# Transformer block with two attention kinds and Strassen-Winograd projections in split FP32

A Trainium2 kernel in Tile, and a series of changes to it. Each change is traced through the code, then its result is given.

Python generators yield operations for PE, DVE, ACT, Pool and SP, and `schedule` plays them against a modelled clock, so the order in which `issue` calls `op.fn()` becomes the program order. Input and output projections run as lists of products in `program`, mostly the seven Winograd products, with each operand split into a high F32R part and a remainder and accumulated in PSUM halves of 256 columns. Attention runs beside them in the spare PSUM banks 5, 6 and 7: even groups weight keys through a reversed running sum, odd groups through a softmax with a bias. Keys in `done`, together with `buffer`, `take` and their releases, decide when a generator may go on. Semaphores between engines are generated from the accesses in code order, and the results go to `out` by DMA.

## The inputs

The reference program's inputs, by name, type and shape:

~~~text
x: float32 [1, 512, 2048]
norm_g: float32 [1, 2048]
w_in: float32 [1, 2048, 8192]
q_norm_g: float32 [1, 128]
k_norm_g: float32 [1, 128]
rel_bias: float32 [1, 8, 320]
w_out: float32 [1, 2048, 2048]
~~~

## The kernel

This version passes the check below. Parts that the changes do not touch are left out, as marked.

~~~python
import heapq
from contextlib import ExitStack
import concourse.bass as bass
import concourse.tile as tile
from concourse import mybir
from concourse._compat import with_exitstack
F32 = mybir.dt.float32
F32R = mybir.dt.float32r
BF16 = mybir.dt.bfloat16
AF = mybir.ActivationFunctionType
ALU = mybir.AluOpType
PSUM = bass.MemoryType.PSUM
P = 128
S = 512
D = 2048
NT = S // P
NK = D // P
HD = 128
NH = 8
NG = 8
REL_CLIP = 256
CHUNK = 64
EPS = 1e-6
NEG_BIG = -1e30
SCALE = HD ** -0.5
TABLES = "natural_log_exp_and_others"
H = 256
NP = 7
NU = 4 * NG
NR = 4
NJ = 8
WINOGRAD = (("A11", "B11", 0), ("A12", "B21", 1), ("s3", "T3", 2), ("A22", "T4", 7), ("s1", "T1", 3),
            ("s4", "B22", 6), ("s2", "T2", 4))
LAST = tuple(WINOGRAD[i] for i in (0, 1, 2, 6, 4, 5, 3))
END = tuple(WINOGRAD[i] for i in (0, 6, 2, 4, 1, 5, 3))
FIRST = tuple(WINOGRAD[i] for i in (0, 1, 6, 2, 4, 3, 5))
BOTH = (("A11", "B1", 1), ("A21", "B1", 7), ("A12", "B2", 1), ("A22", "B2", 7))
PLAIN = (("A1", "B11", 1), ("A2", "B21", 1), ("A2", "B22", 6), ("A1", "B12", 6))
ALONE = {1: 0, 6: 1, 7: 2, 5: 3}, {1: 0, 7: 1, 6: 2, 5: 3}
COVERS = dict(B1=("B11", "B12"), B2=("B21", "B22"))
TWO = {1: (1, 6), 7: (7, 5)}, {1: (1, 7), 6: (6, 5)}
TOKENS = dict(B11=0, B21=1, B22=2, T1=3, T3=4, T2=5, T4=6)
SLOT = dict(A1=0, A11=0, A21=1, s3=1, A2=4, A12=4, A22=5, s1=8, s4=9, s2=12)
PLAIN_STEPS = 8
SPARE = (5, 6, 7)
WARM = 8
@with_exitstack
def trunk_kernel(ctx: ExitStack, tc: tile.TileContext, xT, xn, wi, wqk, wo, ng, qg, kg, rel, out):
    nc = tc.nc
    cp = ctx.enter_context(tc.tile_pool(name="cp", bufs=1))
    wp = ctx.enter_context(tc.tile_pool(name="wp", bufs=1))
    ps = ctx.enter_context(tc.tile_pool(name="ps", bufs=1, space=PSUM))
    dp = ctx.enter_context(tc.tile_pool(name="dp", bufs=1, space=bass.MemoryType.DRAM))
    ctx.enter_context(tc.manual_schedule())
    act, dve, pe, sp, pool = nc.scalar, nc.vector, nc.tensor, nc.sync, nc.gpsimd
    def single(shape, name, dt=F32):
        return cp.tile(shape, dt, tag=name, name=name)
    def tmp(shape, tag, name, dt=F32, bufs=1):
        return wp.tile(shape, dt, tag=tag, name=name, bufs=bufs)
# ... lines 60 to 70 left out
    R = single([P, S], "R")
    never = single([P, P], "never")
    banks = ps.tile([P, 8, S], F32, tag="banks", name="banks")
    halves = banks.rearrange("p a (b c) -> p (a b) c", c=H)
    mixd = [dp.tile([P, S], F32, tag=f"mixd{i}", name=f"mixd{i}") for i in range(2 * NG)]
    sp.dma_start(ng_t, ng)
    clock = [0.0]
    events, ready, waiting = [], dict(PE=[], DVE=[], ACT=[], POOL=[], SP=[]), []
    busy = dict.fromkeys(ready, 0.0)
    held = dict.fromkeys(ready, 0.0)
    dma_free = [0.0]
    count = [0]
    done = set()
    def later(t, fn):
        count[0] += 1
        heapq.heappush(events, (t, count[0], fn))
    class Op:
        def __init__(self, engine, cost, fn, due=None, lag=0.0, quick=False):
            self.engine, self.cost, self.fn, self.lag, self.quick = engine, cost, fn, lag, quick
            self.due = due if callable(due) else (lambda d=clock[0] + LATE if due is None else due: d)
            self.hold = False
    LATE = 5.0
    RATE, LANDING = 290e3, 2.4
    def DV(w, fn, due=None, n=1):
        return Op("DVE", (0.075 + 1.04e-3 * w) * n, fn, due)
    def AC(w, fn, due=None, n=1):
        return Op("ACT", (0.085 + 0.85e-3 * w) * n, fn, due)
    def STT(w, fn, due=None):
        return Op("DVE", 0.13 + 1.04e-3 * w, fn, due)
    def M(cost, fn):
        return Op("PE", cost, fn, 0.0)
    def G(cost, fn, due=None):
        return Op("POOL", cost, fn, due)
    def L_(nbytes, fn, due=None):
        return Op("SP", 0.47, fn, due, lag=nbytes)
    def advance(gen, rank):
        r = next(gen, None)
        if r is None:
            return
        if isinstance(r, Op):
            wait = 0.06 if r.engine != "PE" else 1.4 if position[0] < at_step[step_of[NU-4, 0]] else 0.6
            later(clock[0] + wait, lambda: ready[r.engine].append((r, gen, rank, count[0])))
        else:
            waiting.append((rank, r, gen))
    def spawn(gen, rank=(0,)):
        advance(gen, rank)
    def issue(engine, op):
        op.fn()
        busy[engine] = clock[0] + op.cost
        if op.lag:
            dma_free[0] = max(dma_free[0], clock[0] + op.cost) + op.lag / RATE
            return busy[engine] if op.quick else dma_free[0] + LANDING
        return busy[engine] + (0.17 if engine == "PE" else 0.1)
    def schedule(next_product):
        while True:
            while True:
                go_on = False
                for w in sorted(waiting, key=lambda w: w[0]):
                    if w in waiting and w[1]():
                        waiting.remove(w)
                        advance(w[2], w[0])
                        go_on = True
                if not go_on:
                    break
            for e in ready:
                if busy[e] > clock[0] + 1e-9:
                    continue
                if ready[e]:
                    k = min(ready[e], key=lambda k: (k[0].due(), k[3]))
                    if clock[0] < held[e] - 1e-9 and k[0].due() > clock[0] + 1.5:
                        continue
                    ready[e].remove(k)
# ... lines 143 to 164 left out
    NS = len(steps_)
    def chunk(u):
        g, kind = u // 4, u % 4
        return (16 if g % 2 else 0) + kind * 4 + g // 2
    def rows(n):
        u, r = steps_[n]
        if u < NU:
            return (wi[chunk(u), h + r // 2, :, r % 2 * 2:r % 2 * 2 + 2, :] for h in (0, 2))
        q, i, h = u - NU, r // 2, r % 2
        return (wo[2 * i + k, q, :, h, :].rearrange("p (a b) -> p a b", b=H) for k in (1, 0))
    program = []
    at_step = {}
    def put(n, a, names):
        at_step.setdefault(n, len(program))
        program.extend((n, x, a) for x in names)
    def plain(u, r):
        return u < 2 or u == NU and r < PLAIN_STEPS
    def alone(u):
        return plain(u, (NR if u < NU else NJ) - 1)
    for n, (u, r) in enumerate(steps_):
        names = (BOTH if u < NU else PLAIN) if plain(u, r) else LAST if r == (NR if u < NU else NJ) - 1 else FIRST if u > NU and r == 0 else WINOGRAD
        if n == 0:
            for kk in range(2):
                put(n, 0, [x + ((kk,),) for x in names])
        elif u < NU:
            put(n, 0, names)
        elif u == NU + 3 and r > NJ - 3:
            if r == NJ - 1:
                for a in range(2):
                    for x in END if a else LAST:
                        for n_ in (n - 1, n):
                            put(n_, a, (x,))
        elif r in (0, NJ - 1):
            for a in range(2):
                put(n, a, names)
        else:
            for x in names:
                for a in range(2):
                    put(n, a, (x,))
    at_part, last_use, last_half = {}, {}, {}
    def wide(x):
        return x[1] in COVERS or x[0] in ("A1", "A2")
    def filled(u, x):
        if wide(x):
            return TWO[u >= NU][x[2]]
        return (4, 5) if x[0] == "s2" and not (u == NU and PLAIN_STEPS) else (x[2],)
# ... lines 211 to 215 left out
    having = [[n for n in range(NS) if (n, p_) in at_part] for p_ in range(2)]
    step_of = {s_: n for n, s_ in enumerate(steps_)}
    blocks = [1 if steps_[n][0] >= NU or len(x) > 3 else 2 for n, x, a in program]
    takes = [(0.71 if wide(x) else 0.37) * b_ for (n, x, a), b_ in zip(program, blocks)]
    begins = [0.0]
    for t_ in takes:
        begins.append(begins[-1] + t_)
    position = [0]
    def need(k, before=0.0):
        return lambda: clock[0] + begins[k] - begins[position[0]] - before
    wt_, whl = {}, {}
    def load(n, i, kk=None):
        if n not in wt_:
            wt_[n] = tmp([P, 14 * P], "wt", f"wt{n}", bufs=3)
        x = slice(0, 2) if kk is None else slice(kk, kk + 1)
        sp.dma_start(wt_[n][:, 2 * i * H:2 * (i + 1) * H].rearrange("p (a b) -> p a b", b=H)[:, x, :], list(rows(n))[i][:, x, :])
        if i and kk != 0:
            done.add(("loading", n))
    def some(x, first, *steps):
        v = x[:, first * P:(first + 1) * P]
        return bass.AP(tensor=v.tensor, offset=v.offset, ap=[v.ap[0]] + [[d * P, 2] for d in steps] + [[1, P]])
    def step_weights(n):
# ... lines 238 to 240 left out
        if n < 2:
# ... lines 242 to 246 left out
            return
        def both():
            for i in range(2):
                load(n, i)
# ... lines 251 to 255 left out
    def landed_half(n, k, i, kk):
        at_ = dma_free[0] + LANDING
        later(at_, lambda: None)
        yield lambda: clock[0] >= at_ - 1e-9
        yield from split(n, 0, k, i, kk)
    def sums(n, k0, k1):
        t = wt_[n]
        yield DV(512, lambda: dve.tensor_tensor(out=some(t, 8, -7, 2), in0=some(t, 5, -5, 2), in1=some(t, 1, 0, 2), op=ALU.add),
                need(k0, 4))
        spawn(split(n, 0, k0), (0, n))
        yield DV(256, lambda: dve.tensor_tensor(out=some(t, 12, 1), in0=some(t, 8, 2), in1=some(t, 0, 2), op=ALU.add), need(k1, 4))
        yield DV(256, lambda: dve.tensor_tensor(out=some(t, 9, 2), in0=some(t, 12, 1), in1=some(t, 4, 2), op=ALU.add), need(k1, 3.5))
        yield from split(n, 1, k1)
    def split(n, part, k, piece=None, kk=None):
# ... lines 270 to 275 left out
        yield lambda: ((i < 1 or ("hi", having[part][i - 1], part) in done)
                       and (i < 2 or position[0] > last_use[having[part][i - 2], part]))
        def hi():
            if (n, part) not in whl:
                whl[n, part] = tmp([P, 2, w], f"w{part}", f"w{part}_{n}", F32R, bufs=2)
                done.add(("hi", n, part))
            act.copy(whl[n, part][:, 0, c], t)
        yield AC(c.stop - c.start, hi, need(k, 2.6))
        h, l = whl[n, part][:, 0, :], whl[n, part][:, 1, :]
        yield DV(c.stop - c.start, lambda: dve.tensor_tensor(out=l[:, c], in0=t, in1=h[:, c].bitcast(F32), op=ALU.subtract),
                 need(k, 0.5))
        for x in (2,) if part else (0, 1) if piece is None else (piece,):
            done.add(("w", n, x) if kk is None else ("w", n, x, kk))
        if part or all(("w", n, x) in done or all(("w", n, x, y) in done for y in range(2)) for x in range(2)):
            done.add(("split", n, part))
    def weights(n, name, kk=None):
# ... lines 292 to 294 left out
        if kk is None:
            if name in ("A1", "A2"):
                return x[:, :, a * P:(a + 4) * P]
            if d == 1:
                return x[:, :, a * P:(a + 2) * P]
            v = x[:, :, a * P:(a + 1) * P]
            return bass.AP(tensor=v.tensor, offset=v.offset, ap=list(v.ap[:2]) + [[d * P, 2], [1, P]])
        a = (a + kk * d) * P
        return x[:, :, a:a + P]
    X = {}
    XB, xb_tiles, staged = {}, {}, {}
    STAGE = "qk", "qk", "cq", "ck", "cv", "cg"
    HOME = "cq", "ck", "qk", "cq", "cv", "cg", "cq", "qk"
    SUMS = "qk", "qk", "qk", "qk", "qk", "ck", "qk", "ck"
    XB_HOME = ("L", "bias") + ("wth",) * 3 + ("wtl",) * 3
    def xb(j):
        tag, i = XB_HOME[j], XB_HOME[:j].count(XB_HOME[j])
        if tag not in xb_tiles:
            shape = [P, S] if j < 2 else [P, 13, P]
            xb_tiles[tag] = tmp(shape, tag, f"xb{tag}", F32R)
        t = xb_tiles[tag] if j < 2 else xb_tiles[tag].rearrange("p a b -> p (a b)")[:, i * S:(i + 1) * S]
        XB[j] = t.rearrange("p (a b) -> p a b", b=H)
        return t[:, :H], t[:, H:]
    def activations(j, mixed):
        if mixed:
            g = j // 2 * 2
            yield lambda: (("store", g, j % 2) in done and ("store", g + 1, j % 2) in done
                           and position[0] > at_step[step_of[NU - 1, j // 2]] + 6)
            yield lambda: ("scores", 2 * NG - 1) in done if HOME[j] == "qk" else emptied(HOME[j], NG - 1)
            k = at_step[step_of[NU, j]]
            kt, dt = at_step[step_of[NU + plain(NU, j), j]], 0
        else:
            k = at_step[step_of[0, j // 2]] + (len(BOTH) if j == 1 else 0)
            kt, dt = (at_step[step_of[0, 3]], 8) if j < 2 else (at_step[step_of[2, 0]], 4) if j < 4 else (at_step[step_of[2, j // 2]], 0)
        lot = ("stage", HOME[j] if mixed else j % 6)
        yield lambda: lot not in done
        done.add(lot)
        if mixed:
            if HOME[j] == "qk" and "qk" not in staged:
                staged["qk"] = tmp([P, 2, 4 * H], "qk", "xm")
            r = staged["qk"][:, 0, :] if HOME[j] == "qk" else tmp([P, 4 * H], HOME[j], f"x{j}{mixed}")
        elif STAGE[j % 6] == "qk":
            if "x" not in staged:
                staged["x"] = tmp([P, 2, 4 * H], "qk", "xq")
            r = staged["x"][:, j % 2, :]
        else:
            r = tmp([P, 4 * H], STAGE[j % 6], f"x{j}")
        X[j] = wp.tile([P, 2, 7, H], F32R, tag=f"x{j}", name=f"x{j}", bufs=1)
        h, l = X[j][:, 0], X[j][:, 1]
        f = lambda x: x.rearrange("p a b -> p (a b)")
        a, b = (mixd[NJ + j], mixd[j]) if mixed else (xT[:, j, :], xT[:, j + NJ, :])
        queue, engine = (act, "ACT") if j == 0 and not mixed else (sp, "SP")
        first = lambda: queue.dma_start(r.rearrange("p (a b) -> p a b", b=H)[:, 0:4:3, :], a.rearrange("p (a b) -> p a b", b=H))
        second = lambda: queue.dma_start(r[:, H:3 * H], b)
        one = ("B11",), f(h[:, :1]), f(l[:, :1])
        spawn(raw(j, mixed, Op(engine, 0.47, first, need(k, 10), lag=P * 2048), r, k,
                  [(0, 1) + one] + ([(3, 4, ("B12",)) + ((f(h[:, 6:]), f(l[:, 6:])) if not mixed else (None, None))] if not mixed or plain(NU, j) else []), j, not mixed, kt, dt), (0, 0, j))
        spawn(raw(j, mixed, Op(engine, 0.47, second, need(k + 2 * mixed, 9), lag=P * 2048), r, k + 2,
                  [(1, 3, ("B21", "B22"), f(h[:, 1:3]), f(l[:, 1:3]))], j + NJ, not mixed, kt, dt), (0, 0, j))
        yield lambda: all(("scaled", j, i, mixed) in done for i in (j, j + NJ))
        if mixed:
            lot_t = ("sums", "qk") if SUMS[j] == "qk" else ("stage", SUMS[j])
            yield lambda: lot_t not in done and ("scores", 2 * NG - 1) in done
            done.add(lot_t)
            if SUMS[j] == "qk" and "qk" not in staged:
                staged["qk"] = tmp([P, 2, 4 * H], "qk", "xm")
            t = staged["qk"][:, 1, :] if SUMS[j] == "qk" else tmp([P, 4 * H], SUMS[j], f"xt{j}{mixed}")
            two = lambda x: x.rearrange("p (a b) -> p a b", b=H)
            yield DV(512, lambda: dve.tensor_tensor(out=two(t[:, :2 * H]), in0=r[:, None, 3 * H:].to_broadcast([P, 2, H]),
                                                   in1=two(r)[:, 0:3:2, :], op=ALU.subtract), need(kt, dt + 4))
            yield DV(256, lambda: dve.tensor_tensor(out=t[:, 2 * H:3 * H], in0=t[:, :H], in1=r[:, 2 * H:3 * H], op=ALU.subtract), need(kt, dt + 4))
            yield DV(256, lambda: dve.tensor_tensor(out=t[:, 3 * H:], in0=t[:, 2 * H:3 * H], in1=r[:, H:2 * H], op=ALU.add), need(kt, dt + 4))
        else:
            tag = ("v", "wth", "wtl")[j % 3]
            yield lambda: ("sums", tag) not in done
            done.add(("sums", tag))
            shape = [P, 2, S] if tag == "v" else [P, 13, P]
            t = tmp(shape, tag, f"xt{j}").rearrange("p a b -> p (a b)")[:, :4 * H]
            q = lambda x, i: x[:, i * H:(i + 1) * H]
            g1, g2 = ng_t[:, j:j + 1], ng_t[:, j + NJ:j + NJ + 1]
            for o, i, g_, b_, op in ((0, 0, g1, q(r, 3), ALU.subtract), (1, 2, g2, q(r, 3), ALU.subtract),
                                     (2, 2, g2, q(t, 0), ALU.subtract), (3, 1, g2, q(t, 2), ALU.add)):
                yield STT(256, lambda: dve.scalar_tensor_tensor(out=q(t, o), in0=q(r, i), scalar=g_, in1=b_, op0=ALU.mult, op1=op,
                                                              reverse1=op == ALU.subtract), need(kt, dt + 4))
        spawn(released(j, lot, mixed), (0, 0, j))
        if not mixed:
            yield lambda: position[0] >= at_step[step_of[1, j // 2]] + len(BOTH)
        yield AC(1024, lambda: act.copy(f(h[:, 3:]), t), need(kt, dt + 2.6))
        yield DV(1024, lambda: dve.tensor_tensor(out=f(l[:, 3:]), in0=t, in1=f(h[:, 3:]).bitcast(F32), op=ALU.subtract), need(kt, dt + 0.5))
        done.update(("x", j, x, mixed) for x in ("T1", "T2", "T3", "T4"))
        done.remove(lot_t if mixed else ("sums", tag))
        names = ("B11", "B21") + (("B12",) if not mixed or plain(NU, j) else ())
        yield lambda: all(("x", j, x, mixed) in done for x in names)
        done.add(("staged", j, mixed))
    def released(j, lot, mixed):
        names = ("B11", "B21") + (("B12",) if not mixed or plain(NU, j) else ())
        yield lambda: all(("x", j, x, mixed) in done for x in names)
        done.remove(lot)
        done.add(("released", j, mixed))
    START = at_step[1]
    def raw(j, mixed, load_, r, k, parts, channels, scaled, kt, dt):
        yield load_
        g_ = ng_t[:, channels:channels + 1] if scaled else None
# ... lines 398 to 403 left out
        done.add(("scaled", j, channels, mixed))
    def raw_split(j, mixed, r, k, gain, x0, x1, names, h, l):
        if h is None:
            last = 2 * NG - 1
# ... lines 408 to 420 left out
        done.update(("x", j, x, mixed) for x in names)
    def three(o, lh, ll, rh, rl, start, stop, early=False, **kw):
        pe.matmul(o, lh, rh, start=start, stop=False, **kw)
        for x, y in ((ll, rh), (lh, rl)) if early else ((lh, rl), (ll, rh)):
            pe.matmul(o, x, y, start=False, stop=stop and (x is ll) != early, **kw)
    def unit_banks(u, a):
        if alone(u):
            return ((0, 1), (2, 3))[u] if u < NU else ((4, 0), (1, 3))[a]
        if a:
            return 3, 5, 6, 7
        b = 4 * (sequence.index(u) - 1) if u < NU else 4
        return [(b + i) % 5 for i in range(4)]
    def place(u, a, half):
        b = unit_banks(u, a)
        half = ALONE[u >= NU][half] if alone(u) else half
        return b[half // 2] * 2 + half % 2
# ... lines 437 to 502 left out
        def after():
            for y in filled(u, program[k][1]):
                if last_half[u, a, y] == k:
                    done.add(("product", u, y, a))
            if last_half[u, a, half] == k:
                if (u, a) not in combining:
                    combining.add((u, a))
                    spawn((copied if alone(u) else ending if u == NU + 3 and a else combine)(u, a), (0, 0))
# ... lines 511 to 524 left out
    def view(u):
        if u < NU:
            return lambda x: x
        return lambda x: x.rearrange("p (b c) -> p b c", c=P) if len(x.shape) == 2 else x.rearrange("p a (b c) -> p a b c", c=P)
    def pair(u, a, x, y):
        i, j = place(u, a, x), place(u, a, y)
        return halves[:, i:j + 1:j - i, :]
    def copied(u, a):
        there = lambda *x: lambda: all(("product", u, y, a) in done for y in x)
        c, t = yield from result(u, a)
        for f, (x, y) in enumerate(((1, 6), (7, 5)) if u < NU else ((1, 7), (6, 5))):
            yield there(x, y)
            yield AC(512, lambda: act.copy(c[f] if u < NU else t[:, f, :], pair(u, a, x, y) if u < NU else banks[:, place(u, a, x) // 2, :]), clock[0] + 1)
            for z in (x, y):
                del holder[place(u, a, z)]
        yield from finish(u, a, t)
# ... lines 541 to 550 left out
    def combine(u, a):
        there = lambda *x: lambda: all(("product", u, y, a) in done for y in x)
        def soon(d, half=None):
            t = clock[0] + d
            k = None if half is None else next_use.get((u, a, place(u, a, half) // 2))
            if k is None:
                return t
            wanted = need(k, 1.0)
            return lambda: min(t, wanted())
        one = lambda x: halves[:, place(u, a, x), :]
        v = view(u)
        tag = "bias" if a else "U"
        def free(*names):
            for x in names:
                del holder[place(u, a, x)]
        def urgent(op):
            op.hold = u >= NU
            return op
# ... lines 569 to 572 left out
        def first():
            x.append(tmp([P, S], tag, "U").rearrange("p (a b) -> p a b", b=H))
            act.copy(x[0], pair(u, a, 0, 1))
# ... lines 576 to 605 left out
            def both_x():
                sub_(w[1], w[1], xf[0][:, 1])
                add_(w[0], w[0], xf[1][:, 0])
# ... lines 609 to 624 left out
    def ending(u, a):
        there = lambda *x: lambda: all(("product", u, y, a) in done for y in x)
        one = lambda x: halves[:, place(u, a, x), :]
        v = view(u)
        def free(*names):
            for x in names:
                del holder[place(u, a, x)]
        def add(o, x, y, op=ALU.add):
            return DV(256, lambda: dve.tensor_tensor(out=o, in0=x, in1=y, op=op), 0.0)
        yield there(0)
        x = []
        def first():
            x.append(tmp([P, S], "bias", "U").rearrange("p (a b) -> p a b", b=H))
            act.copy(x[0][:, 0], one(0))
        yield AC(256, first, 0.0)
        p1, u4 = v(x[0][:, 0]), v(x[0][:, 1])
        free(0)
        c, t = yield from result(u, a)
        xf = xres[a].rearrange("p h (b f c) -> p h b f c", f=2, c=P)
        xf = [xf[:, :, :, f, :] for f in range(2)]
        spawn(apart(c[0][:, 0], p1, xf[0][:, 0], "c11"), (0, 0))
        yield there(4, 5)
        u2, u3 = c[0][:, 1], c[1][:, 0]
        yield add(u2, v(one(4)), p1)
        yield add(u2, v(one(5)), u2)
        free(4, 5)
        yield there(2)
        yield add(u3, v(one(2)), u2, ALU.subtract)
        free(2)
        yield add(c[1][:, 1], u3, xf[1][:, 1])
        spawn(apart(u3, u3, xf[1][:, 0], "c21"), (0, 0))
        yield there(3)
        yield add(c[1][:, 1], v(one(3)), c[1][:, 1])
        yield add(u4, v(one(3)), u2, ALU.subtract)
        free(3)
        yield add(c[0][:, 1], xf[0][:, 1], u4, ALU.subtract)
        yield there(1)
        yield lambda: "c11" in done
        yield add(c[0][:, 0], v(one(1)), c[0][:, 0])
        free(1)
        where = lambda h: out[(2 * h + a) * P:(2 * h + a + 1) * P, (u - NU) * S:(u - NU + 1) * S]
        yield there(6)
        yield add(c[0][:, 1], v(one(6)), c[0][:, 1])
        free(6)
        spawn(stored(lambda: sp.dma_start(where(1), t[:, 1, :])), (0, 0))
        yield there(7)
        yield lambda: "c21" in done
        yield add(c[1][:, 0], v(one(7)), c[1][:, 0])
        free(7)
        yield from stored(lambda: sp.dma_start(where(0), t[:, 0, :]))
    def block(u, c, w):
        yield G(0.8, lambda: pool.tensor_tensor(out=c, in0=w[0], in1=w[1], op=ALU.add), clock[0])
        done.add(("block", u))
    def apart(c, p, x, name):
        yield G(0.75, lambda: pool.tensor_tensor(out=c, in0=p, in1=x, op=ALU.add), clock[0])
        done.add(name)
    def aside(c, x, f):
        yield G(0.75, lambda: pool.tensor_tensor(out=c, in0=c, in1=x, op=ALU.add), clock[0])
        done.add(("aside", f))
    def stored(fn, f=None):
        yield lambda: f is None or ("aside", f) in done
        yield L_(P * 2048, fn, clock[0])
    def residual(u, a, co, h, rows_, qs):
        op = G(1.2, lambda: pool.dma_start(co[:, h, :], xn_rows(rows_)[:, qs], accum_op=ALU.add))
        yield op
        later_ = clock[0] + 5.0
        later(later_, lambda: None)
        yield lambda: clock[0] >= later_ - 1e-9
        yield L_(P * 2048, lambda: sp.dma_start(out[rows_, qs], co[:, h, :]))
        done.add(("stored", u, a, h))
    def xn_rows(rows_):
        return xn[rows_.start // P]
    xres = {}
    def residual_load(a):
        tag = ("v", "qk")[a]
        yield lambda: position[0] >= at_step[step_of[NU + 1, 1]]
        def fn():
            xres[a] = t = tmp([P, 2, S], tag, f"xres{a}")
            for h in range(2):
                sp.dma_start(t[:, h, :], xn[2 * h + a][:, 3 * S:])
        yield Op("SP", 0.94, fn, None, lag=P * 4096)
        done.add(("xres", a))
    def emptied(tag, g):
        n = head(g, 1)
        k = ("cq", "ck", "cv", "cg").index(tag)
        if g < 0:
            return ("released", k + 2, 0) in done
        if k == 0 and g % 2 and ("read", n, 2) not in done:
            return False
        return (("read", n, 0), ("read", n, 1), ("c_v", g), ("store", g, 1))[k] in done
# ... lines 715 to 720 left out
        def newton():
            dve.tensor_tensor(out=w, in0=y, in1=y, op=ALU.mult)
            dve.tensor_tensor(out=w, in0=w, in1=v, op=ALU.mult)
            dve.tensor_scalar(out=w, in0=w, scalar1=-0.5, scalar2=1.5, op0=ALU.mult, op1=ALU.add)
            dve.tensor_tensor(out=y, in0=y, in1=w, op=ALU.mult)
        yield DV(4, newton, n=5)
        done.remove("nwt")
    def x_stats():
        yield lambda: position[0] > 18
        for t in range(NT):
            for i in range(4):
                k, = yield from buffer("W")
                spawn(x_stat(t, i, k), (0, 1))
                yield lambda: ("stat", t, i, "load") in done
    def x_stat(t, i, k):
        x = []
        def fn():
            x.append(tmp([P, S], "W", "xs", bufs=3))
            sp.dma_start(x[0], xn[t][:, i * S:(i + 1) * S])
            done.add(("stat", t, i, "load"))
        yield L_(P * 2048, fn, 45.0 + 0.1 * (4 * t + i))
        x_, = x
        yield AC(512, lambda: act.activation(x_, x_, AF.Square, accum_out=ssx[:, t * 4 + i:t * 4 + i + 1]), 75.0)
        drop("W", k)
        done.add(("stat", t, i))
    def x_rstd():
        yield lambda: all(("stat", t, i) in done for t in range(NT) for i in range(4))
        def fn():
            dve.tensor_reduce(out=vx, in_=ssx.rearrange("p (a b) -> p a b", b=4), axis=mybir.AxisListType.X, op=ALU.add)
            dve.tensor_scalar(out=vx, in0=vx, scalar1=1.0 / D, scalar2=EPS, op0=ALU.mult, op1=ALU.add)
        yield DV(16, fn, 0.0, n=2)
        yield from rsqrt(vx, rstd, NT)
        yield DV(4, lambda: dve.tensor_tensor(out=rstd2, in0=rstd, in1=rstd, op=ALU.mult), 0.0)
        yield DV(4, lambda: dve.tensor_scalar(out=rstds, in0=rstd, scalar1=SCALE, scalar2=None, op0=ALU.mult), 0.0)
        ks = yield from buffer("W", 2)
        o = tmp([P, P], "W", "ones", F32R, bufs=3)
        d = tmp([P, S], "W", "diag", bufs=3)
        yield G(0.3, lambda: pool.memset(o.bitcast(F32), 1.0))
        for t in range(NT):
            yield DV(128, lambda: dve.tensor_scalar(out=d[:, t * P:(t + 1) * P], in0=ident, scalar1=rstd[:, t:t + 1], scalar2=None,
                                                   op0=ALU.mult), 0.0)
        k, = yield from buffer("L")
        h, l = tmp([P, S], "bias", "dh", F32R), tmp([P, S], "L", "dl", F32R)
        yield AC(512, lambda: act.copy(h, d), 0.0)
        yield DV(512, lambda: dve.tensor_tensor(out=l, in0=d, in1=h.bitcast(F32), op=ALU.subtract), 0.0)
        i = yield from take("R")
        def spread():
            pe.matmul(banks[:, i, :], o, h, start=True, stop=False)
            pe.matmul(banks[:, i, :], o, l, start=False, stop=True)
        yield M(0.5, spread)
        drop("L", k)
        for k in ks:
            drop("W", k)
        yield DV(512, lambda: dve.tensor_copy(R, banks[:, i, :]), 0.0)
        give(i)
        done.add("R")
    C = {}
    qk, vv, wt, wT, tm, bias = {}, {}, {}, {}, {}, {}
    owner = {}
    live = dict(L=[], W=[])
    def take(who):
        yield lambda: len(owner) < len(SPARE)
        i = next(i for i in SPARE if i not in owner)
        owner[i] = who
        return i
    def give(i):
        del owner[i]
    def buffer(tag, n=1):
        ring, most = live[tag], dict(L=1, W=3)[tag]
        yield lambda: not any(ring[i] for i in range(len(ring) + n - most) if i >= 0)
        ring += [True] * n
        return [len(ring) - n + i for i in range(n)]
    def drop(tag, i):
        live[tag][i] = False
    def head(g, h):
        return 2 * g + h
    def qk_of(g, h):
        n = head(g, h)
        yield lambda: ("scores", n - 1) in done if n else ("unit", 1) in done and all(("released", j, 0) in done for j in (0, 1, 6, 7))
        if n not in qk:
            qk[n] = tmp([P, 4, S], "qk", f"qk{n}", F32R)
        return qk[n]
    def prep_a(g, kind, h):
        yield lambda: "R" in done and ("unit", 4 * g + kind) in done
        f = C[g, kind][:, h, :]
        if kind:
            yield DV(512, lambda: dve.tensor_tensor(out=f, in0=f, in1=R, op=ALU.mult))
        t = yield from qk_of(g, h)
        yield AC(512, lambda: act.copy(t[:, 2 * kind, :], f))
        yield DV(512, lambda: dve.tensor_tensor(out=t[:, 2 * kind + 1, :], in0=f, in1=t[:, 2 * kind, :].bitcast(F32), op=ALU.subtract))
        done.add(("read", head(g, h), kind))
        done.add(("prep", head(g, h), kind))
    def scores(z, n, b):
        m = P * (b + 1)
        t = qk[n]
        s_ = slice(b * P, (b + 1) * P)
        if b == 0:
            pe.matmul(z[:, :2 * P].rearrange("p (a b) -> p a b", a=2), t[:, 0, s_], t[:, 2:, :m], start=True, stop=False, skip_group_check=True)
            pe.matmul(z[:, :m], t[:, 1, s_], t[:, 2, :m], start=False, stop=True, skip_group_check=True)
            return
        three(z[:, :m], t[:, 0, s_], t[:, 1, s_], t[:, 2, :m], t[:, 3, :m], True, True)
    def score(g, h):
        n = head(g, h)
        yield lambda: all(("prep", n, k) in done for k in range(2)) and (n == 0 or ("scores", n - 1) in done)
        for b in range(NT):
            i = None
            if g % 2 == 0:
                i, = yield from buffer("L")
            else:
                yield lambda: n in bias
            k, = yield from buffer("W")
            z_ = yield from take(("score", n, b))
            w = P * (b + 1)
            L = tmp([P, S], "L", "L")[:, :w] if g % 2 == 0 else None
            W = tmp([P, S], "W", "W", bufs=3)[:, :w]
            yield M(0.05 + 0.35 * w / 256, lambda: scores(banks[:, z_, :], n, b))
            z = banks[:, z_, :w]
            go_on = (n, b, z_, z, L, W, w, i, k) if g % 2 == 0 else (n, b, z_, z, W, w, k)
            spawn((joined if b == 0 else score_a if g % 2 == 0 else score_b)(*go_on), (n, 1))
        done.add(("scores", n))
    def joined(n, b, z_, z, *rest):
        both = banks[:, z_, :2 * P].rearrange("p (a b) -> p b a", a=2)
        z = banks[:, z_, 2 * P:3 * P]
        yield DV(2 * P, lambda: dve.tensor_reduce(out=z, in_=both, axis=mybir.AxisListType.X, op=ALU.add))
        yield from (score_a if len(rest) > 3 else score_b)(n, b, z_, z, *rest)
    def score_a(n, b, z_, z, L, W, w, i, k):
        d = slice(w - P, w)
        q_ = rstds[:, b:b + 1]
        yield DV(P, lambda: dve.tensor_tensor(out=z[:, d], in0=z[:, d], in1=never, op=ALU.add))
        yield AC(w, lambda: act.activation(L, z, AF.Abs, scale=q_))
        yield AC(w, lambda: act.activation(L, L, AF.Exp, scale=-1.0))
        yield AC(w, lambda: act.activation(L, L, AF.Ln, bias=1.0))
        yield AC(w, lambda: act.activation(W, z, AF.Relu, scale=q_))
        yield Op("DVE", 0.08 + 2.1e-3 * w, lambda: dve.tensor_tensor_scan(
            out=W[:, ::-1], data0=L[:, ::-1], data1=W[:, ::-1], initial=0.0, op0=ALU.add, op1=ALU.add))
        drop("L", i)
        yield STT(w, lambda: dve.scalar_tensor_tensor(out=W, in0=z, scalar=q_, in1=W, op0=ALU.mult, op1=ALU.subtract))
        give(z_)
        yield AC(w, lambda: act.activation(W, W, AF.Exp))
        spawn(turn(n, b, W, k), (n, 2))
    ssq = single([P, 2, 2, NT], "ssq")
    vq = single([P, 2, 2, NT], "vq")
    rq = single([P, 2, 2, NT], "rq")
    yn = single([P, 2, NT], "yn")
    yi = single([P, 2, NT], "yi")
    def prep_b(g, kind, h):
        n = head(g, h)
        yield lambda: "R" in done and ("unit", 4 * g + kind) in done
        yield lambda: all(("read", n - 1, k) in done for k in range(2)) if h else kind == 0 or ("read", n, 0) in done
        yield lambda: not h or kind == 0 or ("read", n, 0) in done
        k, = yield from buffer("L")
        t_ = tmp([P, S], "L", "tm")
        i = yield from take(("forth", g, kind, h))
        f = C[g, kind][:, h, :]
        b = banks[:, i, :]
        def turn_(src):
            for t in range(NT):
                pe.transpose(b[:, t * P:(t + 1) * P], src[:, t * P:(t + 1) * P], ident)
        yield M(0.5, lambda: turn_(f))
        def squares():
            for t in range(NT):
                act.activation(t_[:, t * P:(t + 1) * P], b[:, t * P:(t + 1) * P], AF.Square,
                               accum_out=ssq[:, kind, h, t:t + 1])
# ... lines 884 to 888 left out
        def norms():
            dve.tensor_tensor(out=v, in0=ssq[:, kind, h, :], in1=rstd2, op=ALU.mult)
            dve.tensor_scalar(out=v, in0=v, scalar1=1.0 / HD, scalar2=EPS, op0=ALU.mult, op1=ALU.add)
# ... lines 892 to 894 left out
        if kind == 0:
            drop("L", k)
            def both():
                dve.tensor_scalar(out=yn[:, h, :], in0=y, scalar1=-1.0, scalar2=None, op0=ALU.mult)
                dve.reciprocal(out=yi[:, h, :], in_=y)
# ... lines 900 to 902 left out
        def scaled():
            for t in range(NT):
                act.activation(t_[:, t * P:(t + 1) * P], b[:, t * P:(t + 1) * P], AF.Copy, scale=y[:, t:t + 1])
# ... lines 906 to 911 left out
    def heads(n, kind, d, x, scale):
        yield AC(512, lambda: act.activation(d[:, 2 * kind, :], x, AF.Copy, scale=scale))
        yield STT(512, lambda: dve.scalar_tensor_tensor(out=d[:, 2 * kind + 1, :], in0=x, scalar=scale, in1=d[:, 2 * kind, :].bitcast(F32),
                                                       op0=ALU.mult, op1=ALU.subtract))
        done.add(("prep", n, kind))
    def prep_q(g, h):
        n = head(g, h)
        yield lambda: "R" in done and ("unit", 4 * g) in done
        d = yield from qk_of(g, h)
        yield from heads(n, 0, d, C[g, 0][:, h, :], qgs)
        done.add(("read", n, 2))
    def load_bias(g, h):
        n = head(g, h)
        before = n - 1 if h else n - 3
        yield lambda: ("unit", 4 * g) in done and (before < 0 or ("soft", before) in done)
        b = tmp([P, S], "bias", "bias")
        row = rel[g // 2 * 2 + h]
        yield L_(P * 2048, lambda: sp.dma_start(b, bass.AP(tensor=row.tensor, offset=row.offset, ap=[[1, P], [1, S]])))
        yield G(0.4, lambda: pool.memset(b[0:CHUNK, 0:CHUNK], NEG_BIG))
        bias[n] = b
    def score_b(n, b, z_, z, p_, w, k):
        st = tmp([P, 2], "st", "st", bufs=4)
        h = n % 2
        yield lambda: ("factor", n) in done
        yield AC(w, lambda: act.activation(p_, bias[n][:, :w][:, ::-1], AF.Copy, scale=yi[:, h, b:b + 1]))
        yield DV(w, lambda: dve.tensor_tensor_reduce(out=p_, in0=z, in1=p_, scale=-1.0, scalar=3e38,
                                                    op0=ALU.add, op1=ALU.min, accum_out=st[:, 0:1]))
        give(z_)
        if b == NT - 1:
            done.add(("soft", n))
        yield DV(1, lambda: dve.tensor_tensor(out=st[:, 0:1], in0=st[:, 0:1], in1=rq[:, 0, h, b:b + 1], op=ALU.mult))
        yield AC(w, lambda: act.activation(p_, p_, AF.Exp, bias=st[:, 0:1], scale=yn[:, h, b:b + 1], accum_out=st[:, 1:2]))
        yield DV(1, lambda: dve.reciprocal(out=st[:, 1:2], in_=st[:, 1:2]))
        yield AC(w, lambda: act.activation(p_, p_, AF.Copy, scale=st[:, 1:2]))
        spawn(turn(n, b, p_, k), (n, 2))
# ... lines 947 to 953 left out
        def fn():
            for j in range(b + 1):
                pe.transpose(t[:, j * P:(j + 1) * P], src[:, j * P:(j + 1) * P], ident)
# ... lines 957 to 973 left out
        def fn():
            for t in range(NT):
                pe.transpose(b[:, t * P:(t + 1) * P], f[:, t * P:(t + 1) * P], ident)
        yield M(0.5, fn)
        def scaled():
            for t in range(NT):
                act.activation(f[:, t * P:(t + 1) * P], b[:, t * P:(t + 1) * P], AF.Copy, scale=rstd[:, t:t + 1])
# ... lines 981 to 992 left out
        def fn():
            d = vv.pop(n)
            th, tl = wT.pop(n)
            for j in range(NT):
                a = 4 * j
                m = NT - j
                f = lambda x: x[:, a:a + m, :].rearrange("p a c -> p (a c)")
                js = slice(j * HD, (j + 1) * HD)
                three(y[:, j * P:], d[:, 0, js], d[:, 1, js], f(th), f(tl), j == 0, j == NT - 1)
# ... lines 1002 to 1019 left out
    def gates(g):
        yield lambda: "R" in done and ("unit", 4 * g + 3) in done
        f = C[g, 3]
        yield DV(1024, lambda: dve.tensor_tensor(out=f, in0=f, in1=R[:, None, :].to_broadcast([P, 2, S]), op=ALU.mult))
        def silu():
            act.activation(f, f, AF.Silu)
            act.preload_act_table_set(TABLES)
        yield Op("ACT", 3.7, silu)
        done.add(("gates", g))
# ... lines 1029 to 1038 left out
    def constants():
        yield Op("ACT", 1.28, lambda: act.preload_act_table_set(TABLES), -5.0)
        yield lambda: position[0] > 20
        def gains():
            sp.dma_start(qg_t, qg)
            sp.dma_start(kg_t, kg)
        yield Op("SP", 0.94, gains, 25.0)
        yield lambda: position[0] > 60
        yield DV(1, lambda: dve.tensor_scalar(out=qgs, in0=qg_t, scalar1=SCALE, scalar2=None, op0=ALU.mult), 40.0)
# ... lines 1048 to 1071 left out
    schedule(next_product)
    assert not waiting and position[0] == len(program), (position, [w[0] for w in waiting], owner, live)
def kernel(x, norm_g, w_in, q_norm_g, k_norm_g, rel_bias, w_out):
    import numpy as np
    import concourse.bacc as bacc
    from concourse.bass_utils import run_bass_kernel_spmd
    def a(v):
        return np.asarray(v)
# ... lines 1080 to 1096 left out
    aps = {n: nc.dram_tensor(f"in_{n}", v.shape, mybir.dt.from_np(v.dtype), kind="ExternalInput").ap()
           for n, v in ins.items()}
    o = nc.dram_tensor("out", (S, D), F32, kind="ExternalOutput").ap()
# ... lines 1100 to 1104 left out
~~~

## The check

Each version is built for the chip and then run in the instruction-level simulator with its race detector on. The run must end, and the outputs must be finite and agree with the reference within bounds. A version can fail by a data race (a PSUM bank conflict among them), a semaphore race, a deadlock, NaN or inf, wrong values, a read of memory that it has not written, or a refusal by the build. The simulator fills memory that was never written with NaN and refuses most reads of bytes that still belong to an earlier tile. Tile gives a tile its slot at its first write; tiles of one tag take their slots in the order in which the code first writes them, while other ready work may be reordered; a deadlock over slots is found when the kernel is built.

## Change 1, to the kernel above

~~~diff
--- before.py
+++ after.py
@@ -108,7 +108,7 @@
         if r is None:
             return
         if isinstance(r, Op):
-            wait = 0.06 if r.engine != "PE" else 1.4 if position[0] < at_step[step_of[NU-4, 0]] else 0.6
+            wait = 0.06 if r.engine != "PE" else 1.4 if position[0] < at_step[step_of[NU - 4, 0]] else 0.4
             later(clock[0] + wait, lambda: ready[r.engine].append((r, gen, rank, count[0])))
         else:
             waiting.append((rank, r, gen))
@@ -191,7 +191,7 @@
         elif u == NU + 3 and r > NJ - 3:
             if r == NJ - 1:
                 for a in range(2):
-                    for x in END if a else LAST:
+                    for x in LAST:
                         for n_ in (n - 1, n):
                             put(n_, a, (x,))
         elif r in (0, NJ - 1):
~~~

The change shortens a delay used for PE operations in the scheduling model from 0.6 to 0.4 and orders the closing products of both values of `a` by `LAST`, dropping `END` for `a == 1`. Two things are to be checked: whether half 1's matmuls in the bank it shares with half 0 leave half 0 intact for `ending`, and whether every wait in `ending` is met so `schedule` drains.

For `a == 1`, `unit_banks` returns `3, 5, 6, 7`, so halves 0 and 1 are columns 0–255 and 256–511 of bank 3. `LAST` issues halves 0, 1, 2, 4 with 5, 3, 6, 7; `END` issues 0, 4 with 5, 2, 3, 1, 6, 7. Among these closing products bank 3 sees half 0 and then half 1 in both. The key `("product", u, y, a)` for half 0 enters `done` only after its last entry, so its sum is closed. Half 1's matmuls write columns 256–511, and by the Trainium skill (PSUM — Partial Sum Buffer), even a starting matmul clears status bits, not data it does not write. Columns 0–255 stay intact for `act.copy(x[0][:, 0], one(0))`.

`ending` waits for halves 0, 4 and 5, 2, 3, 1, 6, 7. The seven entries of `LAST` fill all eight, and no printed line removes a product key, so an early half 1 is found present at `there(1)`. "c11" and "c21" each follow one Pool operation with no wait before it. The 0.4 moves only the time of entry into `ready`; no predicate changes.

Verdict: it passes the check.

Result: the version passed the check.

## Change 2, on top of change 1

~~~diff
--- before.py
+++ after.py
@@ -658,23 +658,30 @@
         yield add(u4, v(one(3)), u2, ALU.subtract)
         free(3)
         yield add(c[0][:, 1], xf[0][:, 1], u4, ALU.subtract)
-        yield there(1)
-        yield lambda: "c11" in done
-        yield add(c[0][:, 0], v(one(1)), c[0][:, 0])
-        free(1)
+        spawn(first_block(u, c[0][:, 0], x[0][:, 0], one(1), v, there, free), (0, 0))
         where = lambda h: out[(2 * h + a) * P:(2 * h + a + 1) * P, (u - NU) * S:(u - NU + 1) * S]
         yield there(6)
         yield add(c[0][:, 1], v(one(6)), c[0][:, 1])
         free(6)
-        spawn(stored(lambda: sp.dma_start(where(1), t[:, 1, :])), (0, 0))
+        spawn(aboard(lambda: act.dma_start(where(1), t[:, 1, :])), (0, 0))
         yield there(7)
         yield lambda: "c21" in done
         yield add(c[1][:, 0], v(one(7)), c[1][:, 0])
         free(7)
+        yield lambda: "c11 all" in done
         yield from stored(lambda: sp.dma_start(where(0), t[:, 0, :]))
     def block(u, c, w):
         yield G(0.8, lambda: pool.tensor_tensor(out=c, in0=w[0], in1=w[1], op=ALU.add), clock[0])
         done.add(("block", u))
+    def first_block(u, c, x, p, v, there, free):
+        yield there(1)
+        yield lambda: "c11" in done
+        yield AC(256, lambda: act.copy(x, p), 0.0)
+        free(1)
+        yield G(0.75, lambda: pool.tensor_tensor(out=c, in0=c, in1=v(x), op=ALU.add), clock[0])
+        done.add("c11 all")
+    def aboard(fn):
+        yield Op("ACT", 0.47, fn, 0.0, lag=P * 2048)
     def apart(c, p, x, name):
         yield G(0.75, lambda: pool.tensor_tensor(out=c, in0=p, in1=x, op=ALU.add), clock[0])
         done.add(name)
~~~

The change moves half 1's addition out of `ending` into `first_block`, an ACT copy followed by a Pool add, and issues the `where(1)` store from ACT. Two things are to be checked: whether every reader of `p1` in `x[0][:, 0]` is issued before `first_block` overwrites it, and whether both parts of `t[:, 0, :]` are final when the `where(0)` store reads them.

`p1` is a view of `x[0][:, 0]`. It is read by the Pool add of `apart(c[0][:, 0], p1, xf[0][:, 0], "c11")` and by the DVE add `yield add(u2, v(one(4)), p1)`. A generator waits in `ready` with its operation, so `ending` has had the second issued before it reaches `spawn(first_block(`. The first is issued before `done.add(name)` sets "c11", and `first_block` waits for "c11". Both reads precede `act.copy(x, p)` in code, and the generated semaphores hold the copy behind them. `u4` lies in `x[0][:, 1]`, which the copy does not touch.

By the `xf` views that are added into them, the two parts of `t[:, 0, :]` are `c[0][:, 0]` and `c[1][:, 0]`. The second gets its last write from the addition of half 7. The first gets it from the Pool add in `first_block`, which takes half 1 from SBUF and precedes `done.add("c11 all")`. `ending` passes `yield lambda: "c11 all" in done` after the half 7 addition, so the `where(0)` store stands behind both writers.

Verdict: it passes the check.

Result: the version passed the check.

## Change 3, to the kernel above

~~~diff
--- before.py
+++ after.py
@@ -753,22 +753,18 @@
         yield DV(4, lambda: dve.tensor_tensor(out=rstd2, in0=rstd, in1=rstd, op=ALU.mult), 0.0)
         yield DV(4, lambda: dve.tensor_scalar(out=rstds, in0=rstd, scalar1=SCALE, scalar2=None, op0=ALU.mult), 0.0)
         ks = yield from buffer("W", 2)
-        o = tmp([P, P], "W", "ones", F32R, bufs=3)
+        o = tmp([P, P], "W", "ones", bufs=3)
         d = tmp([P, S], "W", "diag", bufs=3)
-        yield G(0.3, lambda: pool.memset(o.bitcast(F32), 1.0))
+        yield G(0.3, lambda: pool.memset(o, 1.0))
         for t in range(NT):
             yield DV(128, lambda: dve.tensor_scalar(out=d[:, t * P:(t + 1) * P], in0=ident, scalar1=rstd[:, t:t + 1], scalar2=None,
                                                    op0=ALU.mult), 0.0)
-        k, = yield from buffer("L")
-        h, l = tmp([P, S], "bias", "dh", F32R), tmp([P, S], "L", "dl", F32R)
-        yield AC(512, lambda: act.copy(h, d), 0.0)
-        yield DV(512, lambda: dve.tensor_tensor(out=l, in0=d, in1=h.bitcast(F32), op=ALU.subtract), 0.0)
         i = yield from take("R")
         def spread():
-            pe.matmul(banks[:, i, :], o, h, start=True, stop=False)
-            pe.matmul(banks[:, i, :], o, l, start=False, stop=True)
-        yield M(0.5, spread)
-        drop("L", k)
+            for t in range(NT):
+                s_ = slice(t * P, (t + 1) * P)
+                pe.matmul(banks[:, i, s_], o, d[:, s_], start=True, stop=True)
+        yield M(1.0, spread)
         for k in ks:
             drop("W", k)
         yield DV(512, lambda: dve.tensor_copy(R, banks[:, i, :]), 0.0)
@@ -814,10 +810,6 @@
         m = P * (b + 1)
         t = qk[n]
         s_ = slice(b * P, (b + 1) * P)
-        if b == 0:
-            pe.matmul(z[:, :2 * P].rearrange("p (a b) -> p a b", a=2), t[:, 0, s_], t[:, 2:, :m], start=True, stop=False, skip_group_check=True)
-            pe.matmul(z[:, :m], t[:, 1, s_], t[:, 2, :m], start=False, stop=True, skip_group_check=True)
-            return
         three(z[:, :m], t[:, 0, s_], t[:, 1, s_], t[:, 2, :m], t[:, 3, :m], True, True)
     def score(g, h):
         n = head(g, h)
~~~

The change spreads `rstd` into `R` with four plain F32 matmuls in place of a split F32R pair, and lets `scores` compute block 0 through `three`. Two things are to be checked: whether all of `banks[:, z_, :2 * P]` that `joined` reduces is written by `scores` for that block, and whether each `start=True` matmul in `spread` leaves the columns written before it intact.

At `b == 0`, `m` is 128. `scores` now has one path, `three(z[:, :m], ...)`, and its three matmuls all write columns 0–127. `score` still spawns `joined` for that block, which views `banks[:, z_, :2 * P]` as two groups of 128 and adds column 128 + c to column c. Of the 256 columns read, 128 have a writer in this block. `z_` comes from `SPARE`, banks 5 to 7, while products before unit `NU` stay in banks 0–4 through `(b + i) % 5` and the `alone` pairs, so none of those products fills the rest. Columns 128–255 hold an earlier owner's leftovers or, in a spare bank not yet written that far, nothing.

`spread` writes four disjoint ranges of 128 columns, each a complete group of one matmul. A start clears status bits of the bank and not data, as the Trainium skill (PSUM — Partial Sum Buffer) states, so all 512 columns are there for `R`. That place holds. The `dve.tensor_reduce` in `joined` reads PSUM that its block never wrote.

Verdict: it reads memory that it has not written, or goes out of bounds.

Result: the version read memory that it had not written, or went out of bounds.

~~~text
RuntimeError: Attempt to read data for psum tensor banks_81 (id: 1) accessed memory that's partially uninitialized
~~~
